# A change to a kernel

A Trainium2 kernel in Tile. Each change is traced through the code before it is run; then its result is given, and at the end why.

## The inputs

From the reference program:

~~~python
D_MODEL = 1024
BATCH = 1
SEQ = 512
DEPTH = 2
HEAD_DIM = 64
N_SB_HEADS = 12
SB_WIDTH = N_SB_HEADS * HEAD_DIM
N_MEM_HEADS = 4
MEM_WIDTH = N_MEM_HEADS * HEAD_DIM
MEM_TOKENS = 256
MIX_WIDTH = SB_WIDTH + MEM_WIDTH
POOL_WINDOWS = (2, 4, 8, 16)
N_POOL_GROUPS = len(POOL_WINDOWS)
POOL_WIDTH = SB_WIDTH
POOL_GROUP = POOL_WIDTH // N_POOL_GROUPS
D_FF = -(-8 * D_MODEL // (3 * 256)) * 256
SB_BLOCK = 128
N_A_LAYERS = DEPTH // 2
N_B_LAYERS = DEPTH - N_A_LAYERS
EPS = 1e-6
kernel_name = "yoco_pool_stickbreak_hybrid"
_drawn_inputs = setup_inputs
def setup_inputs(seed: int = 0) -> dict:
    key = jax.random.key(seed)
    ks = jax.random.split(key, 24)
    f32 = jnp.float32
    out_gain = (2.0 * DEPTH) ** -0.5
    def w(k, shape, fan_in, gain=1.0):
        return jax.random.normal(k, shape, f32) * (gain * fan_in ** -0.5)
    def g(k, shape):
        return 1.0 + 0.05 * jax.random.normal(k, shape, f32)
    na, nb = N_A_LAYERS, N_B_LAYERS
    return {
        "x": jax.random.normal(ks[0], (BATCH, SEQ, D_MODEL), f32),
        "mem": jax.random.normal(ks[1], (BATCH, MEM_TOKENS, D_MODEL), f32),
        "mem_norm": g(ks[2], (D_MODEL,)),
        "a_norm_mix": g(ks[3], (na, D_MODEL)),
        "a_w_in": w(ks[4], (na, D_MODEL, MIX_WIDTH), D_MODEL),
        "a_w_group": w(ks[5], (na, N_POOL_GROUPS, POOL_GROUP, POOL_GROUP), POOL_GROUP),
        "a_scale": g(ks[6], (na, POOL_WIDTH)),
        "a_w_mem_kv": w(ks[7], (na, D_MODEL, 2 * MEM_WIDTH), D_MODEL),
        "a_w_out": w(ks[8], (na, MIX_WIDTH, D_MODEL), MIX_WIDTH, out_gain),
        "a_norm_ffn": g(ks[9], (na, D_MODEL)),
        "a_w_gu": w(ks[10], (na, D_MODEL, 2 * D_FF), D_MODEL),
        "a_w_down": w(ks[11], (na, D_FF, D_MODEL), D_FF, out_gain),
        "kv_norm": g(ks[12], (D_MODEL,)),
        "w_kv": w(ks[13], (D_MODEL, 2 * SB_WIDTH), D_MODEL),
        "b_norm_mix": g(ks[14], (nb, D_MODEL)),
        "b_w_q": w(ks[15], (nb, D_MODEL, MIX_WIDTH), D_MODEL),
        "b_w_mem_kv": w(ks[16], (nb, D_MODEL, 2 * MEM_WIDTH), D_MODEL),
        "b_w_out": w(ks[17], (nb, MIX_WIDTH, D_MODEL), MIX_WIDTH, out_gain),
        "b_norm_ffn": g(ks[18], (nb, D_MODEL)),
        "b_w_gu": w(ks[19], (nb, D_MODEL, 2 * D_FF), D_MODEL),
        "b_w_down": w(ks[20], (nb, D_FF, D_MODEL), D_FF, out_gain),
        "final_norm": g(ks[21], (D_MODEL,)),
    }
def setup_inputs(seed=0):
    import zlib
    import numpy as np
    out = dict(_drawn_inputs(seed))
    spreads = {}
    factors = {'mem_norm': 8.0,
     'a_norm_mix': 3.14,
     'a_scale': 2.838,
     'a_norm_ffn': 2.81,
     'kv_norm': 4.167,
     'b_norm_mix': 8.0,
     'b_norm_ffn': 3.206}
    for name, (base, spread) in spreads.items():
        noise = np.random.default_rng([zlib.crc32(name.encode()), seed]).standard_normal(out[name].shape)
        drawn = base * np.exp(spread * noise) if base else spread * noise
        out[name] = __import__('jax').numpy.asarray(drawn.astype(out[name].dtype))
    for name, factor in factors.items():
        out[name] = (out[name] * factor).astype(out[name].dtype)
    return out
~~~

## The kernel

This version passes the check below.

~~~python
from contextlib import ExitStack
import numpy as np
import concourse.bass as bass
import concourse.tile as tile
from concourse import mybir
from concourse.masks import make_identity
from concourse._compat import with_exitstack
F32 = mybir.dt.float32
F32R = mybir.dt.float32r
AF = mybir.ActivationFunctionType
ALU = mybir.AluOpType
AX = mybir.AxisListType
PSUM = bass.MemoryType.PSUM
P = 128
S = 512
D = 1024
KD = D // P
M = 256
FF = 2816
NJ = FF // P
PARTS = [(0, 12), (12, 22)]
EPS = 1e-6
SCALE = 0.125
G_MEM, G_AMIX, G_AFFN, G_KV, G_BMIX, G_BFFN, G_FIN = range(7)
WINDOWS = (2, 4, 8, 16)
IN_GROUPS = [(3, 4, 5, 6), (0, 1, 2, 7)]
A_ORDER = (3, 4, 5, 6, 0, 1, 2, 7)
B_ORDER = (6, 7, 0, 1, 2, 3, 4, 5)
NSLOT = 64
NRAW = 5
QKV_GROUPS = [
    [("q", 6), ("q", 7), ("k", 0), ("q", 0)],
    [("k", 1), ("q", 1), ("k", 2), ("q", 2)],
    [("k", 3), ("q", 3), ("k", 4), ("q", 4)],
    [("k", 5), ("q", 5)],
]
class Net:
    def __init__(self, ctx, tc, a, out):
        self.ctx, self.tc, self.nc, self.a, self.out = ctx, tc, tc.nc, a, out
        nc = self.nc
        self.const = ctx.enter_context(tc.tile_pool(name="const", bufs=1))
        self.wp = ctx.enter_context(tc.tile_pool(name="wp", bufs=4))
        self.tp = ctx.enter_context(tc.tile_pool(name="tp", bufs=NSLOT))
        self.vp = ctx.enter_context(tc.tile_pool(name="vp", bufs=4))
        self.pp = ctx.enter_context(tc.tile_pool(name="pp", bufs=8, space=PSUM))
        self.gains = self.const.tile([P, 7 * KD + 6], F32, name="gains")
        nc.scalar.dma_start(self.gains, a["gains"])
        self.ident = self.const.tile([P, P], F32, name="ident")
        make_identity(nc, self.ident)
        self.ones = self.const.tile([P, 1], F32, name="ones")
        nc.gpsimd.memset(self.ones, 1.0)
        self.mhalf = self.const.tile([P, 4], F32, name="mhalf")
        nc.gpsimd.memset(self.mhalf, -0.5)
        self.xh = [None] * KD
        self.xl = [None] * KD
    def t(self, name, dtype=F32, cols=S):
        return self.tp.tile([P, cols], dtype, tag="t", name=name)
    def small(self, name, cols):
        return self.tp.tile([P, cols], F32, tag="small", name=name, bufs=12)
    def ps(self, name):
        return self.pp.tile([P, S], F32, tag="ps", name=name)
    def gain(self, g, k):
        return self.gains[:, g * KD + k:g * KD + k + 1]
    def ascale(self, n):
        return self.gains[:, 7 * KD + n:7 * KD + n + 1]
    def stream(self, name):
        w = self.a[name]
        nch, _, cb, cols = w.shape
        for c in range(nch):
            t = self.wp.tile([P, cb, cols], F32, tag="wraw", name=f"wr_{name}_{c}", bufs=NRAW)
            self.nc.sync.dma_start(t, w[c])
            for b in range(cb):
                yield t[:, b, :]
    def wsplit(self, w, k, gains=None):
        nc = self.nc
        cols = w.shape[-1]
        wh = self.wp.tile([P, cols], F32R, tag="wh", name="wh", bufs=4)
        wl = self.wp.tile([P, cols], F32R, tag="wl", name="wl", bufs=4)
        if gains is None:
            nc.scalar.copy(wh, w)
            nc.vector.tensor_tensor(out=wl, in0=w, in1=wh.bitcast(F32), op=ALU.subtract)
        else:
            for c0, c1, g in gains:
                nc.scalar.activation(wh[:, c0:c1], w[:, c0:c1], AF.Copy, scale=self.gain(g, k))
                nc.vector.scalar_tensor_tensor(
                    out=wl[:, c0:c1], in0=w[:, c0:c1], scalar=self.gain(g, k),
                    in1=wh.bitcast(F32)[:, c0:c1], op0=ALU.mult, op1=ALU.subtract)
        return wh, wl
    def split(self, src, name="sp"):
        cols = src.shape[-1]
        h = self.t(name + "h", F32R, cols)
        lo = self.t(name + "l", F32R, cols)
        self.nc.scalar.copy(h, src)
        self.nc.vector.tensor_tensor(out=lo, in0=src, in1=h.bitcast(F32), op=ALU.subtract)
        return h, lo
    def mm3(self, ps, wh, wl, xh, xl, first, last):
        mm = self.nc.tensor.matmul
        mm(ps, wh, xh, start=first, stop=False)
        mm(ps, wh, xl, start=False, stop=False)
        mm(ps, wl, xh, start=False, stop=last)
    def stat_add(self, st, src, eng):
        nc = self.nc
        sq = self.t("sq", F32, src.shape[-1])
        nc.scalar.activation(sq, src, AF.Square)
        if "acc" not in st:
            st["acc"] = sq
        else:
            eng.tensor_tensor(out=st["acc"], in0=st["acc"], in1=sq, op=ALU.add)
    def stat_end(self, st):
        nc = self.nc
        acc = st["acc"]
        width = acc.shape[-1]
        nt = width // P
        ps = self.ps("ps_ss")
        for t in range(nt):
            nc.tensor.matmul(ps[:, t:t + 1], acc[:, t * P:(t + 1) * P], self.ones, start=True, stop=True)
        var = self.small("var", nt)
        nc.vector.tensor_scalar(out=var, in0=ps[:, :nt], scalar1=1.0 / D, scalar2=EPS, op0=ALU.mult, op1=ALU.add)
        rs = self.small("rs", nt)
        nc.gpsimd.tensor_tensor(out=rs, in0=var, in1=self.mhalf[:, :nt], op=ALU.pow)
        bc = self.t("bc", F32, width)
        nc.vector.tensor_copy(bc.rearrange("p (t f) -> p t f", t=nt), rs.unsqueeze(2).broadcast_to([P, nt, P]))
        pb = self.ps("ps_bc")
        for t in range(nt):
            nc.tensor.transpose(pb[:, t * P:(t + 1) * P], bc[:, t * P:(t + 1) * P], self.ident)
        rb = self.t("rb", F32, width)
        nc.scalar.copy(rb, pb[:, :width])
        return rs, rb
    def new_x(self, n, src):
        self.xh[n], self.xl[n] = self.split(src, "x")
    def old_x(self, n, src):
        nc = self.nc
        x = self.t("x")
        nc.vector.tensor_tensor(out=x, in0=src, in1=self.xh[n].bitcast(F32), op=ALU.add)
        nc.vector.tensor_tensor(out=x, in0=x, in1=self.xl[n].bitcast(F32), op=ALU.add)
        return x
    def gemm(self, bricks, ks, rhs, nb, gains=None):
        ps = [self.ps("acc") for _ in range(nb)]
        for i, k in enumerate(ks):
            wh, wl = self.wsplit(next(bricks), k, gains)
            xh, xl = rhs(k)
            for n in range(nb):
                b = slice(n * P, (n + 1) * P)
                self.mm3(ps[n], wh[:, b], wl[:, b], xh, xl, i == 0, i == len(ks) - 1)
            yield ps
    def xr(self, k):
        return self.xh[k], self.xl[k]
    def ffn(self, name, gidx, x, st, final=False):
        nc = self.nc
        rb = None
        gu = self.stream(f"{name}_gu")
        dn = self.stream(f"{name}_down")
        nst = {}
        for pi, (j0, j1) in enumerate(PARTS):
            end = pi == len(PARTS) - 1
            hs = []
            for j in range(j0, j1, 2):
                for ps in self.gemm(gu, range(KD), self.xr, 4, [(0, 512, gidx)]):
                    if rb is None:
                        rb = self.stat_end(st)[1]
                for i in range(2):
                    g1 = self.t("g1")
                    nc.vector.tensor_tensor(out=g1, in0=ps[2 * i], in1=rb, op=ALU.mult)
                    u1 = self.t("u1")
                    nc.vector.tensor_tensor(out=u1, in0=ps[2 * i + 1], in1=rb, op=ALU.mult)
                    sg = self.t("sg")
                    nc.scalar.activation(sg, g1, AF.Sigmoid)
                    nc.gpsimd.tensor_tensor(out=u1, in0=g1, in1=u1, op=ALU.mult)
                    nc.vector.tensor_tensor(out=u1, in0=u1, in1=sg, op=ALU.mult)
                    hs.append(self.split(u1, "h"))
            for ng in range(2):
                for ps in self.gemm(dn, range(j1 - j0), lambda k: hs[k], 4):
                    pass
                for i in range(4):
                    n = 4 * ng + i
                    nc.vector.tensor_tensor(out=x[n], in0=ps[i], in1=x[n], op=ALU.add)
                    if end:
                        if not final:
                            self.new_x(n, x[n])
                        self.stat_add(nst, x[n], nc.vector if final else nc.gpsimd)
        if final:
            rb = self.stat_end(nst)[1]
            for n in range(KD):
                o = self.t("o")
                nc.vector.scalar_tensor_tensor(
                    out=o, in0=x[n], scalar=self.gain(G_FIN, n), in1=rb, op0=ALU.mult, op1=ALU.mult)
                nc.sync.dma_start(self.out[:, n, :], o)
        return nst
    def stack_q(self, qf):
        nc = self.nc
        out = []
        for par in range(2):
            r, o = par * 64, 64 - par * 64
            t = self.t("qs", F32R)
            nc.scalar.copy(t[r:r + 64], qf[r:r + 64])
            nc.vector.tensor_tensor(out=t[o:o + 64], in0=qf[r:r + 64], in1=t.bitcast(F32)[r:r + 64], op=ALU.subtract)
            out.append(t)
        return out
    def dup_k(self, kf):
        nc = self.nc
        n = kf.shape[-1]
        out = []
        for par in range(2):
            r, o = par * 64, 64 - par * 64
            if n == S:
                h, lo = self.t("kh", F32R), self.t("kl", F32R)
            else:
                hl = self.t("khl", F32R)
                h, lo = hl[:, :n], hl[:, n:]
            nc.scalar.copy(h[r:r + 64], kf[r:r + 64])
            nc.scalar.copy(h[o:o + 64], kf[r:r + 64])
            nc.vector.tensor_tensor(out=lo[r:r + 64], in0=kf[r:r + 64], in1=h.bitcast(F32)[r:r + 64], op=ALU.subtract)
            nc.scalar.copy(lo[o:o + 64], lo.bitcast(F32)[r:r + 64])
            out.append((h, lo))
        return out
    def stack_v(self, ps, nh, rs):
        nc = self.nc
        v = self.t("v4", F32R) if nh == 4 else self.vp.tile([P, nh * P], F32R, tag="v", name="v")
        v = v.rearrange("p (h d) -> p h d", h=nh)
        src = ps.rearrange("p (h d) -> p h d", h=nh)
        nc.scalar.activation(v[:, :, 0:64], src, AF.Copy, scale=rs)
        nc.vector.scalar_tensor_tensor(
            out=v[:, :, 64:128], in0=src, scalar=rs, in1=v.bitcast(F32)[:, :, 0:64], op0=ALU.mult, op1=ALU.subtract)
        return v
    def apply_v(self, blocks, v, widths, o, r):
        nc = self.nc
        av = self.ps("av")
        nkb = len(widths)
        at = [None] * nkb
        def use(kb):
            h, lo = at[kb]
            t0 = S - widths[kb]
            nc.tensor.matmul(av[:, t0:], v(kb), h, start=kb == 0, stop=False)
            nc.tensor.matmul(av[:, t0:], v(kb), lo, start=False, stop=kb == nkb - 1)
        for kb in range(nkb):
            w = widths[kb]
            tp = self.ps("tp")
            q0 = (S - w) // P
            for i in range(w // P):
                nc.tensor.transpose(tp[:, i * P:(i + 1) * P], blocks(q0 + i, kb), self.ident)
            at[kb] = self.split(tp[:, :w], "at")
            if kb:
                use(kb - 1)
            yield
        use(nkb - 1)
        yield
        tb = self.t("tb")
        nc.scalar.copy(tb[0:64], av[64:128])
        nc.vector.tensor_tensor(out=o[r:r + 64], in0=av[0:64], in1=tb[0:64], op=ALU.add)
        yield
    def mem_head(self, qs, kd, v, o, r):
        nc = self.nc
        kh, kl = kd
        pts = []
        for pr in range(2):
            pt = self.t("pt")
            pts.append(pt)
            z = self.ps("zm")
            for i in range(2):
                t = 2 * pr + i
                nc.tensor.matmul(z[:, i * M:(i + 1) * M], qs[:, t * P:(t + 1) * P], kh, start=True, stop=False)
                nc.tensor.matmul(z[:, i * M:(i + 1) * M], qs[:, t * P:(t + 1) * P], kl, start=False, stop=True)
            mx = self.small("mx", 2)
            nc.vector.tensor_reduce(out=mx, in_=z.rearrange("p (a m) -> p a m", a=2), axis=AX.X, op=ALU.max)
            nc.vector.tensor_scalar(out=mx, in0=mx, scalar1=-SCALE, scalar2=None, op0=ALU.mult)
            sm = self.small("sm", 2)
            for i in range(2):
                b = slice(i * M, (i + 1) * M)
                nc.scalar.activation(pt[:, b], z[:, b], AF.Exp, scale=SCALE, bias=mx[:, i:i + 1],
                                     accum_out=sm[:, i:i + 1])
            nc.vector.reciprocal(sm, sm)
            for i in range(2):
                b = slice(i * M, (i + 1) * M)
                nc.vector.tensor_scalar(out=pt[:, b], in0=pt[:, b], scalar1=sm[:, i:i + 1], scalar2=None, op0=ALU.mult)
            yield
        yield from self.apply_v(
            lambda t, kb: pts[t // 2][:, (t % 2) * M + kb * P:(t % 2) * M + (kb + 1) * P], v, [S, S], o, r)
    def sb_weights(self, qs, kd, at):
        nc = self.nc
        kh, kl = kd
        for qb in range(4):
            end = (qb + 1) * P
            d0 = qb * P
            z = self.ps("zs")
            q = qs[:, d0:end]
            nc.tensor.matmul(z[:, :end], q, kh[:, :end], start=True, stop=False)
            nc.tensor.matmul(z[:, :end], q, kl[:, :end], start=False, stop=True)
            be, nb = self.t("be"), self.t("nb")
            nc.scalar.activation(nb[:, :end], z[:, :end], AF.Sigmoid, scale=-SCALE)
            nc.scalar.activation(be[:, :end], z[:, :end], AF.Sigmoid, scale=SCALE)
            nc.gpsimd.affine_select(out=nb[:, d0:end], in_=nb[:, d0:end], pattern=[[-1, P]], base=0,
                                    channel_multiplier=1, compare_op=ALU.is_gt, fill=1.0)
            nc.gpsimd.affine_select(out=be[:, d0:end], in_=be[:, d0:end], pattern=[[-1, P]], base=0,
                                    channel_multiplier=1, compare_op=ALU.is_gt, fill=0.0)
            it = self.t("it")
            nc.vector.tensor_tensor_scan(out=it[:, :end][:, ::-1], data0=nb[:, :end][:, ::-1],
                                         data1=nb[:, :end][:, ::-1], initial=1.0, op0=ALU.mult, op1=ALU.bypass)
            nc.vector.tensor_tensor(out=be[:, :end - 1], in0=be[:, :end - 1], in1=it[:, 1:end], op=ALU.mult)
            at.append(be)
            yield
def weave(main, *sides, n=1):
    last = None
    for last in main:
        for _ in range(n):
            for side in sides:
                if next(side, 0) != 0:
                    break
    return last
def drain(g):
    for _ in g:
        pass
def lockstep(*gs):
    gs = list(gs)
    while gs:
        for g in list(gs):
            try:
                next(g)
            except StopIteration:
                gs.remove(g)
        yield
@with_exitstack
def trunk_kernel(ctx: ExitStack, tc: tile.TileContext, a, out):
    nc = tc.nc
    net = Net(ctx, tc, a, out)
    def mem_kv(name, mh, ml, rs, rb, res):
        bricks = net.stream(name)
        pk = [net.ps("acck") for _ in range(2)]
        pv = [net.ps("accv") for _ in range(2)]
        for k in range(KD):
            wh, wl = net.wsplit(next(bricks), k, [(0, 512, G_MEM)])
            for n in range(2):
                b = slice(n * P, (n + 1) * P)
                net.mm3(pk[n][:, :M], wh[:, b], wl[:, b], mh[k], ml[k], k == 0, k == KD - 1)
            for m in range(2):
                b = slice(m * P, (m + 1) * P)
                net.mm3(pv[m][:, :M], mh[k][:, b], ml[k][:, b], wh[:, M:], wl[:, M:], k == 0, k == KD - 1)
            yield
        kd = []
        for n in range(2):
            kf = net.t("kf", F32, M)
            nc.vector.tensor_tensor(out=kf, in0=pk[n][:, :M], in1=rb(), op=ALU.mult)
            kd += net.dup_k(kf)
        v = [net.stack_v(pv[m][:, :M], 4, rs()[:, m:m + 1]) for m in range(2)]
        res.append((kd, v))
        yield
    def mem_attn(qs, kv, mh, ml):
        kd, v = kv
        for n in range(2):
            o = net.t("om")
            for par in range(2):
                hd = 2 * n + par
                while qs[hd] is None:
                    yield
                yield from net.mem_head(qs[hd], kd[hd], lambda kb: v[kb][:, hd, :], o, par * 64)
            mh[6 + n], ml[6 + n] = net.split(o, "mix")
            yield
    mh, ml = [None] * KD, [None] * KD
    mix = lambda k: (mh[k], ml[k])
    memh, meml = [], []
    mst, kvs = {}, []
    mq = {}
    for k in range(0, KD, 2):
        m2 = net.t("memraw")
        nc.scalar.dma_start(m2.rearrange("p (k m) -> p k m", k=2), a["mem"][:, k:k + 2, :])
        h, lo = net.split(m2, "mem")
        for i in range(2):
            b = slice(i * M, (i + 1) * M)
            memh.append(h[:, b])
            meml.append(lo[:, b])
            net.stat_add(mst, m2[:, b], nc.gpsimd)
    def memstats():
        if "rb" not in mq:
            mq["rs"], mq["rb"] = net.stat_end(mst)
        return mq
    for name in ("a_mem", "b_mem"):
        for _ in mem_kv(name, memh, meml, lambda: mq["rs"], lambda: mq["rb"], kvs):
            memstats()
    st = {}
    for k in range(KD):
        x = net.t("x")
        nc.scalar.dma_start(x, a["x"][:, k, :])
        net.new_x(k, x)
        net.stat_add(st, x, nc.gpsimd)
    inv = net.const.tile([P, 16], F32, name="inv")
    nc.gpsimd.iota(inv, pattern=[[1, 16]], base=1, channel_multiplier=0, allow_small_or_imprecise_dtypes=True)
    nc.vector.reciprocal(inv, inv)
    win = net.stream("a_in")
    rb = None
    ph, pl = [None] * 6, [None] * 6
    qs = [None] * 4
    def pool_tile(n, ps):
        u = net.t("u")
        nc.vector.tensor_tensor(out=u, in0=ps, in1=rb, op=ALU.mult)
        rows = {}
        for half in range(2):
            rows.setdefault((n * P + half * 64) // 192, []).append(half)
        cur, sh = u, 1
        pf = net.t("pf")
        for gi, w in enumerate(WINDOWS):
            need = [h for g, hs in rows.items() if g >= gi for h in hs]
            if not need:
                break
            r0, r1 = min(need) * 64, (max(need) + 1) * 64
            nx = net.t("s")
            eng = nc.gpsimd if gi % 2 else nc.vector
            eng.tensor_tensor(out=nx[r0:r1, sh:], in0=cur[r0:r1, sh:], in1=cur[r0:r1, :S - sh], op=ALU.add)
            nc.vector.tensor_copy(nx[r0:r1, :sh], cur[r0:r1, :sh])
            if gi in rows:
                q0, q1 = min(rows[gi]) * 64, (max(rows[gi]) + 1) * 64
                e = w - 1
                nc.vector.scalar_tensor_tensor(out=pf[q0:q1, e:], in0=nx[q0:q1, e:], scalar=1.0 / w, in1=u[q0:q1, e:],
                                               op0=ALU.mult, op1=ALU.subtract)
                nc.vector.tensor_tensor(out=pf[q0:q1, :e], in0=nx[q0:q1, :e], in1=inv[q0:q1, :e], op=ALU.mult)
                nc.vector.tensor_tensor(out=pf[q0:q1, :e], in0=pf[q0:q1, :e], in1=u[q0:q1, :e], op=ALU.subtract)
            cur, sh = nx, w
        ph[n], pl[n] = net.split(pf, "pp")
    def mem_q(n, ps):
        qf = net.t("qf")
        nc.vector.tensor_tensor(out=qf, in0=ps, in1=rb, op=ALU.mult)
        qs[2 * n], qs[2 * n + 1] = net.stack_q(qf)
    wg = net.stream("a_group")
    def group(sg):
        ps = [net.ps("accg") for _ in range(3)]
        ins = {0: (0, 1), 1: (0, 1, 2), 2: (1, 2)}
        for i in range(3):
            wh, wl = net.wsplit(next(wg), 0)
            for o in range(3):
                if i in ins[o]:
                    b = slice(o * P, (o + 1) * P)
                    net.mm3(ps[o], wh[:, b], wl[:, b], ph[3 * sg + i], pl[3 * sg + i],
                            i == ins[o][0], i == ins[o][-1])
            yield
        for o in range(3):
            n = 3 * sg + o
            h, lo = net.t("mixh", F32R), net.t("mixl", F32R)
            nc.scalar.activation(h, ps[o], AF.Copy, scale=net.ascale(n))
            nc.vector.scalar_tensor_tensor(out=lo, in0=ps[o], scalar=net.ascale(n), in1=h.bitcast(F32),
                                           op0=ALU.mult, op1=ALU.subtract)
            mh[n], ml[n] = h, lo
        yield
    for ps in net.gemm(win, range(KD), net.xr, 4, [(0, 512, G_AMIX)]):
        if rb is None:
            rb = net.stat_end(st)[1]
    mem_q(0, ps[3])
    for i in range(3):
        pool_tile(3 + i, ps[i])
    ma = mem_attn(qs, kvs[0], mh, ml)
    ps = weave(net.gemm(win, range(KD), net.xr, 4, [(0, 512, G_AMIX)]), ma, n=1)
    mem_q(1, ps[3])
    for i in range(3):
        pool_tile(i, ps[i])
    weave(group(1), ma, n=2)
    weave(group(0), ma, n=2)
    st = {}
    wo = net.stream("a_out")
    x = [None] * KD
    for ng in range(2):
        g = net.gemm(wo, A_ORDER, mix, 4)
        if ng == 0:
            for k in A_ORDER:
                while mh[k] is None:
                    next(ma)
                ps = next(g)
                next(ma, None)
        for ps in g:
            pass
        for i in range(4):
            n = 4 * ng + i
            x[n] = net.old_x(n, ps[i])
        if ng == 1:
            for n in range(KD):
                net.new_x(n, x[n])
                net.stat_add(st, x[n], nc.gpsimd)
    st = net.ffn("a", G_AFFN, x, st)
    qst, kst = [None] * 16, [None] * 12
    qm = [None] * 4
    box = {}
    vt = {}
    mh, ml = [None] * KD, [None] * KD
    def qkv(gi):
        tiles = QKV_GROUPS[gi]
        gains = []
        for i, (t, _) in enumerate(tiles):
            g = G_KV if t == "k" else G_BMIX
            if gains and gains[-1][2] == g:
                gains[-1] = (gains[-1][0], (i + 1) * P, g)
            else:
                gains.append((i * P, (i + 1) * P, g))
        for ps in net.gemm(net.stream(f"b_qk{gi}"), range(KD), net.xr, len(tiles), gains):
            if "rb" not in box:
                box["rs"], box["rb"] = net.stat_end(st)
            yield
        for i, (t, n) in enumerate(tiles):
            f = net.t("qkf")
            nc.vector.tensor_tensor(out=f, in0=ps[i], in1=box["rb"], op=ALU.mult)
            if t == "k":
                kst[2 * n], kst[2 * n + 1] = net.dup_k(f)
            elif n < 6:
                qst[2 * n], qst[2 * n + 1] = net.stack_q(f)
            else:
                qm[2 * n - 12], qm[2 * n - 11] = net.stack_q(f)
            yield
    def vproj(half):
        ps = [net.ps("accv") for _ in range(4)]
        bricks = net.stream(f"b_v{half}")
        for k in range(KD):
            wh, wl = net.wsplit(next(bricks), k, [(0, 384, G_KV)])
            for t in range(4):
                b = slice(t * P, (t + 1) * P)
                net.mm3(ps[t][:, :384], net.xh[k][:, b], net.xl[k][:, b], wh, wl, k == 0, k == KD - 1)
            yield
        vt[half] = [net.stack_v(ps[t][:, :384], 6, box["rs"][:, t:t + 1]) for t in range(4)]
        yield
    def sb_apply(h, at, pair):
        while h // 6 not in vt:
            yield
        v = vt[h // 6]
        if h % 2 == 0:
            pair[h // 2] = net.t("ob")
        o = pair[h // 2]
        yield from net.apply_v(lambda qb, kb: at[qb][:, kb * P:(kb + 1) * P],
                               lambda kb: v[kb][:, h % 6, :], [512, 384, 256, 128], o, (h % 2) * 64)
        if h % 2:
            mh[h // 2], ml[h // 2] = net.split(o, "mix")
        yield
    def attention():
        pair = {}
        prev = None
        for h in range(12):
            while qst[h] is None or kst[h] is None:
                yield
            at = []
            gs = [net.sb_weights(qst[h], kst[h], at)]
            if prev is not None:
                gs.append(prev)
            yield from lockstep(*gs)
            prev = sb_apply(h, at, pair)
        yield from prev
    att = attention()
    drain(qkv(0))
    ma = mem_attn(qm, kvs[1], mh, ml)
    weave(qkv(1), ma, n=1)
    weave(vproj(0), ma, att)
    drain(ma)
    weave(qkv(2), att, n=2)
    weave(qkv(3), att, n=2)
    weave(vproj(1), att, n=2)
    st = {}
    wo = net.stream("b_out")
    x = [None] * KD
    for ng in range(2):
        g = net.gemm(wo, B_ORDER, mix, 4)
        if ng == 0:
            for k in B_ORDER:
                while mh[k] is None:
                    next(att)
                ps = next(g)
        for ps in g:
            pass
        for i in range(4):
            n = 4 * ng + i
            x[n] = net.old_x(n, ps[i])
            net.new_x(n, x[n])
            net.stat_add(st, x[n], nc.gpsimd)
    net.ffn("b", G_BFFN, x, st, final=True)
def _feature_major(x):
    x = np.asarray(x)[0]
    return np.ascontiguousarray(x.T.reshape(-1, P, x.shape[0]).transpose(1, 0, 2))
def _chunks(bricks, cb=2):
    b = np.stack(bricks)
    n, p, c = b.shape
    return np.ascontiguousarray(b.reshape(n // cb, cb, p, c).transpose(0, 2, 1, 3))
def _rows(w, k):
    return w[k * P:(k + 1) * P]
def _by_k(w, cols, ks=None):
    ks = range(w.shape[0] // P) if ks is None else ks
    return [_rows(w, k)[:, cols] for k in ks]
def kernel(**inputs):
    import concourse.bacc as bacc
    from concourse.bass_utils import run_bass_kernel_spmd
    w = {k: np.asarray(v) for k, v in inputs.items()}
    arr = {"x": _feature_major(w["x"]), "mem": _feature_major(w["mem"])}
    gains = [w["mem_norm"], w["a_norm_mix"][0], w["a_norm_ffn"][0], w["kv_norm"], w["b_norm_mix"][0],
             w["b_norm_ffn"][0], w["final_norm"], w["a_scale"][0]]
    arr["gains"] = np.ascontiguousarray(np.concatenate([g.reshape(-1, P).T for g in gains], axis=1))
    halves = [slice(0, 512), slice(512, 1024)]
    cols = [np.concatenate([np.arange(n * P, (n + 1) * P) for n in ns]) for ns in IN_GROUPS]
    arr["a_in"] = _chunks([b for c in cols for b in _by_k(w["a_w_in"][0], c)])
    arr["a_out"] = _chunks([b for c in halves for b in _by_k(w["a_w_out"][0], c, A_ORDER)])
    arr["b_out"] = _chunks([b for c in halves for b in _by_k(w["b_w_out"][0], c, B_ORDER)])
    for l in "ab":
        arr[f"{l}_mem"] = _chunks(_by_k(w[f"{l}_w_mem_kv"][0], slice(0, 512)))
        gu, dn = w[f"{l}_w_gu"][0], w[f"{l}_w_down"][0]
        bl = []
        for j in range(0, NJ, 2):
            cols = np.concatenate([np.arange(c, c + P) for c in (j * P, FF + j * P, (j + 1) * P, FF + (j + 1) * P)])
            bl += _by_k(gu, cols)
        arr[f"{l}_gu"] = _chunks(bl)
        bl = []
        for j0, j1 in PARTS:
            for c in halves:
                bl += _by_k(dn, c, range(j0, j1))
        arr[f"{l}_down"] = _chunks(bl)
    grp = np.zeros((2, 3 * P, 3 * P), w["a_w_group"].dtype)
    for g in range(4):
        b = slice((g % 2) * 192, (g % 2 + 1) * 192)
        grp[g // 2, b, b] = w["a_w_group"][0, g]
    arr["a_group"] = _chunks([grp[g, i * P:(i + 1) * P] for g in (1, 0) for i in range(3)], 3)
    for gi, tiles in enumerate(QKV_GROUPS):
        mats = [(w["w_kv"] if t == "k" else w["b_w_q"][0])[:, n * P:(n + 1) * P] for t, n in tiles]
        arr[f"b_qk{gi}"] = _chunks(_by_k(np.concatenate(mats, axis=1), slice(None)))
    for half in range(2):
        arr[f"b_v{half}"] = _chunks(_by_k(w["w_kv"], slice(768 + 384 * half, 768 + 384 * (half + 1))))
    nc = bacc.Bacc("TRN2", target_bir_lowering=False, num_devices=1)
    aps = {}
    feed = {}
    for k, v in arr.items():
        feed[f"in_{k}_dram"] = v
        aps[k] = nc.dram_tensor(f"in_{k}_dram", v.shape, mybir.dt.from_np(v.dtype), kind="ExternalInput").ap()
    out = nc.dram_tensor("out_0_dram", (P, KD, S), F32, kind="ExternalOutput").ap()
    with tile.TileContext(nc) as tc:
        trunk_kernel(tc, aps, out)
    r = run_bass_kernel_spmd(nc, [feed], core_ids=[0])
    y = r.results[0]["out_0_dram"]
    return np.ascontiguousarray(y.transpose(1, 0, 2).reshape(D, S).T)[None]
~~~

## The check

Each version is built for the chip and then run in the instruction-level simulator with its race detector on. The run must end, and the outputs must be finite and agree with the reference within bounds. A version can fail by a data race, a semaphore race, a deadlock, NaN or inf, wrong values, a read of memory that it has not written, or a refusal by the build. The simulator fills memory that was never written with NaN and refuses most reads of bytes that still belong to an earlier tile. Tile gives a tile its slot at its first write; tiles of one tag take their slots in the order in which the code first writes them, while other ready work may be reordered; a deadlock over slots is found when the kernel is built.

## Change 1, to the kernel above

~~~diff
--- before.py
+++ after.py
@@ -29,11 +29,14 @@
 NSLOT = 64
 NRAW = 5
 QKV_GROUPS = [
-    [("q", 6), ("q", 7), ("k", 0), ("q", 0)],
-    [("k", 1), ("q", 1), ("k", 2), ("q", 2)],
-    [("k", 3), ("q", 3), ("k", 4), ("q", 4)],
-    [("k", 5), ("q", 5)],
+    [("q", 6), ("q", 7)],
+    [("k", 0), ("q", 0), ("k", 1), ("q", 1)],
+    [("k", 2), ("q", 2), ("k", 3), ("q", 3)],
+    [("k", 4), ("q", 4), ("k", 5), ("q", 5)],
 ]
+NACC = 4
+RA = (1.0, 1.0, 1.0)
+B_PLAN = [(("g", 0), 0), (("g", 1), 1), (("v", 0), 1), (("g", 2), 1.4), (("g", 3), 1.4), (("v", 1), 1)]
 class Net:
     def __init__(self, ctx, tc, a, out):
         self.ctx, self.tc, self.nc, self.a, self.out = ctx, tc, tc.nc, a, out
@@ -42,7 +45,8 @@
         self.wp = ctx.enter_context(tc.tile_pool(name="wp", bufs=4))
         self.tp = ctx.enter_context(tc.tile_pool(name="tp", bufs=NSLOT))
         self.vp = ctx.enter_context(tc.tile_pool(name="vp", bufs=4))
-        self.pp = ctx.enter_context(tc.tile_pool(name="pp", bufs=8, space=PSUM))
+        self.pp = ctx.enter_context(tc.tile_pool(name="pp", bufs=1, space=PSUM))
+        self.turn = 0
         self.gains = self.const.tile([P, 7 * KD + 6], F32, name="gains")
         nc.scalar.dma_start(self.gains, a["gains"])
         self.ident = self.const.tile([P, P], F32, name="ident")
@@ -57,8 +61,11 @@
         return self.tp.tile([P, cols], dtype, tag="t", name=name)
     def small(self, name, cols):
         return self.tp.tile([P, cols], F32, tag="small", name=name, bufs=12)
-    def ps(self, name):
-        return self.pp.tile([P, S], F32, tag="ps", name=name)
+    def ps(self, name, tag="at"):
+        return self.pp.tile([P, S], F32, tag=tag, name=name, bufs=NACC if tag == "acc" else 8 - NACC)
+    def any_ps(self, name):
+        self.turn = (self.turn + 1) % 8
+        return self.ps(name, "acc" if self.turn < NACC else "at")
     def gain(self, g, k):
         return self.gains[:, g * KD + k:g * KD + k + 1]
     def ascale(self, n):
@@ -134,8 +141,8 @@
         nc.vector.tensor_tensor(out=x, in0=src, in1=self.xh[n].bitcast(F32), op=ALU.add)
         nc.vector.tensor_tensor(out=x, in0=x, in1=self.xl[n].bitcast(F32), op=ALU.add)
         return x
-    def gemm(self, bricks, ks, rhs, nb, gains=None):
-        ps = [self.ps("acc") for _ in range(nb)]
+    def gemm(self, bricks, ks, rhs, nb, gains=None, alone=False):
+        ps = [self.any_ps("acc") if alone else self.ps("acc", "acc") for _ in range(nb)]
         for i, k in enumerate(ks):
             wh, wl = self.wsplit(next(bricks), k, gains)
             xh, xl = rhs(k)
@@ -155,7 +162,7 @@
             end = pi == len(PARTS) - 1
             hs = []
             for j in range(j0, j1, 2):
-                for ps in self.gemm(gu, range(KD), self.xr, 4, [(0, 512, gidx)]):
+                for ps in self.gemm(gu, range(KD), self.xr, 4, [(0, 512, gidx)], True):
                     if rb is None:
                         rb = self.stat_end(st)[1]
                 for i in range(2):
@@ -169,7 +176,7 @@
                     nc.vector.tensor_tensor(out=u1, in0=u1, in1=sg, op=ALU.mult)
                     hs.append(self.split(u1, "h"))
             for ng in range(2):
-                for ps in self.gemm(dn, range(j1 - j0), lambda k: hs[k], 4):
+                for ps in self.gemm(dn, range(j1 - j0), lambda k: hs[k], 4, None, True):
                     pass
                 for i in range(4):
                     n = 4 * ng + i
@@ -222,86 +229,100 @@
         nc.vector.scalar_tensor_tensor(
             out=v[:, :, 64:128], in0=src, scalar=rs, in1=v.bitcast(F32)[:, :, 0:64], op0=ALU.mult, op1=ALU.subtract)
         return v
-    def apply_v(self, blocks, v, widths, o, r):
-        nc = self.nc
-        av = self.ps("av")
-        nkb = len(widths)
-        at = [None] * nkb
-        def use(kb):
-            h, lo = at[kb]
-            t0 = S - widths[kb]
-            nc.tensor.matmul(av[:, t0:], v(kb), h, start=kb == 0, stop=False)
-            nc.tensor.matmul(av[:, t0:], v(kb), lo, start=False, stop=kb == nkb - 1)
-        for kb in range(nkb):
-            w = widths[kb]
-            tp = self.ps("tp")
-            q0 = (S - w) // P
-            for i in range(w // P):
-                nc.tensor.transpose(tp[:, i * P:(i + 1) * P], blocks(q0 + i, kb), self.ident)
-            at[kb] = self.split(tp[:, :w], "at")
-            if kb:
-                use(kb - 1)
+    def transpose_block(self, blocks, q0):
+        nc = self.nc
+        tp = self.ps("tp")
+        for i, blk in enumerate(blocks):
+            nc.tensor.transpose(tp[:, i * P:(i + 1) * P], blk, self.ident)
+        return self.split(tp[:, :len(blocks) * P], "at")
+    def finish_head(self, av, o, r):
+        tb = self.t("tb")
+        self.nc.scalar.copy(tb[0:64], av[64:128])
+        self.nc.vector.tensor_tensor(out=o[r:r + 64], in0=av[0:64], in1=tb[0:64], op=ALU.add)
+    def mem_weights(self, qs, kd, pr):
+        nc = self.nc
+        kh, kl = kd
+        pt = self.t("pt")
+        z = self.ps("zm")
+        for i in range(2):
+            t = 2 * pr + i
+            nc.tensor.matmul(z[:, i * M:(i + 1) * M], qs[:, t * P:(t + 1) * P], kh, start=True, stop=False)
+            nc.tensor.matmul(z[:, i * M:(i + 1) * M], qs[:, t * P:(t + 1) * P], kl, start=False, stop=True)
+        mx = self.small("mx", 2)
+        nc.vector.tensor_reduce(out=mx, in_=z.rearrange("p (a m) -> p a m", a=2), axis=AX.X, op=ALU.max)
+        nc.vector.tensor_scalar(out=mx, in0=mx, scalar1=-SCALE, scalar2=None, op0=ALU.mult)
+        sm = self.small("sm", 2)
+        for i in range(2):
+            b = slice(i * M, (i + 1) * M)
+            nc.scalar.activation(pt[:, b], z[:, b], AF.Exp, scale=SCALE, bias=mx[:, i:i + 1],
+                                 accum_out=sm[:, i:i + 1])
+        nc.vector.reciprocal(sm, sm)
+        for i in range(2):
+            b = slice(i * M, (i + 1) * M)
+            nc.vector.tensor_scalar(out=pt[:, b], in0=pt[:, b], scalar1=sm[:, i:i + 1], scalar2=None, op0=ALU.mult)
+        return pt
+    def sb_weights(self, qs, kd, qb):
+        nc = self.nc
+        kh, kl = kd
+        end = (qb + 1) * P
+        d0 = qb * P
+        z = self.ps("zs")
+        q = qs[:, d0:end]
+        nc.tensor.matmul(z[:, :end], q, kh[:, :end], start=True, stop=False)
+        nc.tensor.matmul(z[:, :end], q, kl[:, :end], start=False, stop=True)
+        be, nb = self.t("be"), self.t("nb")
+        nc.scalar.activation(nb[:, :end], z[:, :end], AF.Sigmoid, scale=-SCALE)
+        nc.scalar.activation(be[:, :end], z[:, :end], AF.Sigmoid, scale=SCALE)
+        nc.gpsimd.affine_select(out=nb[:, d0:end], in_=nb[:, d0:end], pattern=[[-1, P]], base=0,
+                                channel_multiplier=1, compare_op=ALU.is_gt, fill=1.0)
+        nc.gpsimd.affine_select(out=be[:, d0:end], in_=be[:, d0:end], pattern=[[-1, P]], base=0,
+                                channel_multiplier=1, compare_op=ALU.is_gt, fill=0.0)
+        it = self.t("it")
+        nc.vector.tensor_tensor_scan(out=it[:, :end][:, ::-1], data0=nb[:, :end][:, ::-1],
+                                     data1=nb[:, :end][:, ::-1], initial=1.0, op0=ALU.mult, op1=ALU.bypass)
+        nc.vector.tensor_tensor(out=be[:, :end - 1], in0=be[:, :end - 1], in1=it[:, 1:end], op=ALU.mult)
+        return be
+    def heads(self, nh, nu, lag, ready, weights, nkb, blocks, v, vready, done):
+        wts, avs, ats = {}, {}, {}
+        q = []
+        def weigh(h, i):
+            while not ready(h):
+                yield
+            wts[h, i] = weights(h, i)
+        def turn(h, kb):
+            ats[h, kb] = self.transpose_block(blocks(wts, h, kb), kb)
+        def apply(h, kb):
+            while not vready(h):
+                yield
+            hi, lo = ats.pop((h, kb))
+            if kb == 0:
+                avs[h] = self.ps("av")
+            w = hi.shape[-1]
+            av = avs[h]
+            vv = v(h, kb)
+            self.nc.tensor.matmul(av[:, S - w:], vv, hi, start=kb == 0, stop=False)
+            self.nc.tensor.matmul(av[:, S - w:], vv, lo, start=False, stop=kb == nkb - 1)
+        total = nh * max(nu, nkb) + lag + 3
+        per = max(nu, nkb)
+        for s in range(total):
+            h, i = divmod(s, per)
+            if h < nh and i < nu:
+                yield from weigh(h, i)
+            h, i = divmod(s - lag, per)
+            if 0 <= h < nh and i < nkb:
+                turn(h, i)
+            h, i = divmod(s - lag - 1, per)
+            if 0 <= h < nh and i < nkb:
+                yield from apply(h, i)
+                if i == nkb - 1:
+                    done(h, avs.pop(h))
             yield
-        use(nkb - 1)
-        yield
-        tb = self.t("tb")
-        nc.scalar.copy(tb[0:64], av[64:128])
-        nc.vector.tensor_tensor(out=o[r:r + 64], in0=av[0:64], in1=tb[0:64], op=ALU.add)
-        yield
-    def mem_head(self, qs, kd, v, o, r):
-        nc = self.nc
-        kh, kl = kd
-        pts = []
-        for pr in range(2):
-            pt = self.t("pt")
-            pts.append(pt)
-            z = self.ps("zm")
-            for i in range(2):
-                t = 2 * pr + i
-                nc.tensor.matmul(z[:, i * M:(i + 1) * M], qs[:, t * P:(t + 1) * P], kh, start=True, stop=False)
-                nc.tensor.matmul(z[:, i * M:(i + 1) * M], qs[:, t * P:(t + 1) * P], kl, start=False, stop=True)
-            mx = self.small("mx", 2)
-            nc.vector.tensor_reduce(out=mx, in_=z.rearrange("p (a m) -> p a m", a=2), axis=AX.X, op=ALU.max)
-            nc.vector.tensor_scalar(out=mx, in0=mx, scalar1=-SCALE, scalar2=None, op0=ALU.mult)
-            sm = self.small("sm", 2)
-            for i in range(2):
-                b = slice(i * M, (i + 1) * M)
-                nc.scalar.activation(pt[:, b], z[:, b], AF.Exp, scale=SCALE, bias=mx[:, i:i + 1],
-                                     accum_out=sm[:, i:i + 1])
-            nc.vector.reciprocal(sm, sm)
-            for i in range(2):
-                b = slice(i * M, (i + 1) * M)
-                nc.vector.tensor_scalar(out=pt[:, b], in0=pt[:, b], scalar1=sm[:, i:i + 1], scalar2=None, op0=ALU.mult)
-            yield
-        yield from self.apply_v(
-            lambda t, kb: pts[t // 2][:, (t % 2) * M + kb * P:(t % 2) * M + (kb + 1) * P], v, [S, S], o, r)
-    def sb_weights(self, qs, kd, at):
-        nc = self.nc
-        kh, kl = kd
-        for qb in range(4):
-            end = (qb + 1) * P
-            d0 = qb * P
-            z = self.ps("zs")
-            q = qs[:, d0:end]
-            nc.tensor.matmul(z[:, :end], q, kh[:, :end], start=True, stop=False)
-            nc.tensor.matmul(z[:, :end], q, kl[:, :end], start=False, stop=True)
-            be, nb = self.t("be"), self.t("nb")
-            nc.scalar.activation(nb[:, :end], z[:, :end], AF.Sigmoid, scale=-SCALE)
-            nc.scalar.activation(be[:, :end], z[:, :end], AF.Sigmoid, scale=SCALE)
-            nc.gpsimd.affine_select(out=nb[:, d0:end], in_=nb[:, d0:end], pattern=[[-1, P]], base=0,
-                                    channel_multiplier=1, compare_op=ALU.is_gt, fill=1.0)
-            nc.gpsimd.affine_select(out=be[:, d0:end], in_=be[:, d0:end], pattern=[[-1, P]], base=0,
-                                    channel_multiplier=1, compare_op=ALU.is_gt, fill=0.0)
-            it = self.t("it")
-            nc.vector.tensor_tensor_scan(out=it[:, :end][:, ::-1], data0=nb[:, :end][:, ::-1],
-                                         data1=nb[:, :end][:, ::-1], initial=1.0, op0=ALU.mult, op1=ALU.bypass)
-            nc.vector.tensor_tensor(out=be[:, :end - 1], in0=be[:, :end - 1], in1=it[:, 1:end], op=ALU.mult)
-            at.append(be)
-            yield
-def weave(main, *sides, n=1):
-    last = None
+def weave(main, *sides, n=1.0):
+    last, due = None, 0.0
     for last in main:
-        for _ in range(n):
+        due += n
+        while due >= 1.0:
+            due -= 1.0
             for side in sides:
                 if next(side, 0) != 0:
                     break
@@ -309,23 +330,14 @@
 def drain(g):
     for _ in g:
         pass
-def lockstep(*gs):
-    gs = list(gs)
-    while gs:
-        for g in list(gs):
-            try:
-                next(g)
-            except StopIteration:
-                gs.remove(g)
-        yield
 @with_exitstack
 def trunk_kernel(ctx: ExitStack, tc: tile.TileContext, a, out):
     nc = tc.nc
     net = Net(ctx, tc, a, out)
     def mem_kv(name, mh, ml, rs, rb, res):
         bricks = net.stream(name)
-        pk = [net.ps("acck") for _ in range(2)]
-        pv = [net.ps("accv") for _ in range(2)]
+        pk = [net.ps("acck", "acc") for _ in range(2)]
+        pv = [net.ps("accv", "acc") for _ in range(2)]
         for k in range(KD):
             wh, wl = net.wsplit(next(bricks), k, [(0, 512, G_MEM)])
             for n in range(2):
@@ -345,42 +357,26 @@
         yield
     def mem_attn(qs, kv, mh, ml):
         kd, v = kv
-        for n in range(2):
-            o = net.t("om")
-            for par in range(2):
-                hd = 2 * n + par
-                while qs[hd] is None:
-                    yield
-                yield from net.mem_head(qs[hd], kd[hd], lambda kb: v[kb][:, hd, :], o, par * 64)
-            mh[6 + n], ml[6 + n] = net.split(o, "mix")
-            yield
+        o = {}
+        def done(h, av):
+            if h % 2 == 0:
+                o[h // 2] = net.t("om")
+            net.finish_head(av, o[h // 2], (h % 2) * 64)
+            if h % 2:
+                mh[6 + h // 2], ml[6 + h // 2] = net.split(o[h // 2], "mix")
+        def blocks(w, h, kb):
+            return [w[h, t // 2][:, (t % 2) * M + kb * P:(t % 2) * M + (kb + 1) * P] for t in range(4)]
+        return net.heads(4, 2, 3, lambda h: qs[h] is not None, lambda h, i: net.mem_weights(qs[h], kd[h], i),
+                         2, blocks, lambda h, kb: v[kb][:, h, :], lambda h: True, done)
     mh, ml = [None] * KD, [None] * KD
     mix = lambda k: (mh[k], ml[k])
-    memh, meml = [], []
-    mst, kvs = {}, []
-    mq = {}
-    for k in range(0, KD, 2):
-        m2 = net.t("memraw")
-        nc.scalar.dma_start(m2.rearrange("p (k m) -> p k m", k=2), a["mem"][:, k:k + 2, :])
-        h, lo = net.split(m2, "mem")
-        for i in range(2):
-            b = slice(i * M, (i + 1) * M)
-            memh.append(h[:, b])
-            meml.append(lo[:, b])
-            net.stat_add(mst, m2[:, b], nc.gpsimd)
-    def memstats():
-        if "rb" not in mq:
-            mq["rs"], mq["rb"] = net.stat_end(mst)
-        return mq
-    for name in ("a_mem", "b_mem"):
-        for _ in mem_kv(name, memh, meml, lambda: mq["rs"], lambda: mq["rb"], kvs):
-            memstats()
     st = {}
-    for k in range(KD):
+    def load_x(k):
         x = net.t("x")
-        nc.scalar.dma_start(x, a["x"][:, k, :])
+        nc.sync.dma_start(x, a["x"][:, k, :])
         net.new_x(k, x)
         net.stat_add(st, x, nc.gpsimd)
+        return net.xr(k)
     inv = net.const.tile([P, 16], F32, name="inv")
     nc.gpsimd.iota(inv, pattern=[[1, 16]], base=1, channel_multiplier=0, allow_small_or_imprecise_dtypes=True)
     nc.vector.reciprocal(inv, inv)
@@ -420,7 +416,7 @@
         qs[2 * n], qs[2 * n + 1] = net.stack_q(qf)
     wg = net.stream("a_group")
     def group(sg):
-        ps = [net.ps("accg") for _ in range(3)]
+        ps = [net.ps("accg", "acc") for _ in range(3)]
         ins = {0: (0, 1), 1: (0, 1, 2), 2: (1, 2)}
         for i in range(3):
             wh, wl = net.wsplit(next(wg), 0)
@@ -438,19 +434,37 @@
                                            op0=ALU.mult, op1=ALU.subtract)
             mh[n], ml[n] = h, lo
         yield
-    for ps in net.gemm(win, range(KD), net.xr, 4, [(0, 512, G_AMIX)]):
-        if rb is None:
-            rb = net.stat_end(st)[1]
+    for ps in net.gemm(win, range(KD), load_x, 4, [(0, 512, G_AMIX)]):
+        pass
+    rb = net.stat_end(st)[1]
     mem_q(0, ps[3])
     for i in range(3):
         pool_tile(3 + i, ps[i])
-    ma = mem_attn(qs, kvs[0], mh, ml)
-    ps = weave(net.gemm(win, range(KD), net.xr, 4, [(0, 512, G_AMIX)]), ma, n=1)
+    memh, meml = [], []
+    mst, kvs = {}, []
+    mq = {}
+    def load_mem(k):
+        m2 = net.t("memraw")
+        nc.sync.dma_start(m2.rearrange("p (k m) -> p k m", k=2), a["mem"][:, k:k + 2, :])
+        h, lo = net.split(m2, "mem")
+        for i in range(2):
+            b = slice(i * M, (i + 1) * M)
+            memh.append(h[:, b])
+            meml.append(lo[:, b])
+            net.stat_add(mst, m2[:, b], nc.gpsimd)
+    for k, ps in enumerate(net.gemm(win, range(KD), net.xr, 4, [(0, 512, G_AMIX)])):
+        if k % 2:
+            load_mem(k - 1)
     mem_q(1, ps[3])
+    for _ in mem_kv("a_mem", memh, meml, lambda: mq["rs"], lambda: mq["rb"], kvs):
+        if not mq:
+            mq["rs"], mq["rb"] = net.stat_end(mst)
     for i in range(3):
         pool_tile(i, ps[i])
-    weave(group(1), ma, n=2)
-    weave(group(0), ma, n=2)
+    ma = mem_attn(qs, kvs[0], mh, ml)
+    weave(mem_kv("b_mem", memh, meml, lambda: mq["rs"], lambda: mq["rb"], kvs), ma, n=RA[0])
+    weave(group(1), ma, n=RA[1])
+    weave(group(0), ma, n=RA[2])
     st = {}
     wo = net.stream("a_out")
     x = [None] * KD
@@ -467,10 +481,8 @@
         for i in range(4):
             n = 4 * ng + i
             x[n] = net.old_x(n, ps[i])
-        if ng == 1:
-            for n in range(KD):
-                net.new_x(n, x[n])
-                net.stat_add(st, x[n], nc.gpsimd)
+            net.new_x(n, x[n])
+            net.stat_add(st, x[n], nc.gpsimd)
     st = net.ffn("a", G_AFFN, x, st)
     qst, kst = [None] * 16, [None] * 12
     qm = [None] * 4
@@ -501,7 +513,7 @@
                 qm[2 * n - 12], qm[2 * n - 11] = net.stack_q(f)
             yield
     def vproj(half):
-        ps = [net.ps("accv") for _ in range(4)]
+        ps = [net.ps("accv", "acc") for _ in range(4)]
         bricks = net.stream(f"b_v{half}")
         for k in range(KD):
             wh, wl = net.wsplit(next(bricks), k, [(0, 384, G_KV)])
@@ -511,40 +523,24 @@
             yield
         vt[half] = [net.stack_v(ps[t][:, :384], 6, box["rs"][:, t:t + 1]) for t in range(4)]
         yield
-    def sb_apply(h, at, pair):
-        while h // 6 not in vt:
-            yield
-        v = vt[h // 6]
-        if h % 2 == 0:
-            pair[h // 2] = net.t("ob")
-        o = pair[h // 2]
-        yield from net.apply_v(lambda qb, kb: at[qb][:, kb * P:(kb + 1) * P],
-                               lambda kb: v[kb][:, h % 6, :], [512, 384, 256, 128], o, (h % 2) * 64)
-        if h % 2:
-            mh[h // 2], ml[h // 2] = net.split(o, "mix")
-        yield
     def attention():
-        pair = {}
-        prev = None
-        for h in range(12):
-            while qst[h] is None or kst[h] is None:
-                yield
-            at = []
-            gs = [net.sb_weights(qst[h], kst[h], at)]
-            if prev is not None:
-                gs.append(prev)
-            yield from lockstep(*gs)
-            prev = sb_apply(h, at, pair)
-        yield from prev
+        o = {}
+        def done(h, av):
+            if h % 2 == 0:
+                o[h // 2] = net.t("ob")
+            net.finish_head(av, o[h // 2], (h % 2) * 64)
+            if h % 2:
+                mh[h // 2], ml[h // 2] = net.split(o[h // 2], "mix")
+        def blocks(w, h, kb):
+            return [w[h, qb][:, kb * P:(kb + 1) * P] for qb in range(kb, 4)]
+        return net.heads(12, 4, 5, lambda h: qst[h] is not None and kst[h] is not None,
+                         lambda h, i: net.sb_weights(qst[h], kst[h], i), 4, blocks,
+                         lambda h, kb: vt[h // 6][kb][:, h % 6, :], lambda h: h // 6 in vt, done)
     att = attention()
-    drain(qkv(0))
     ma = mem_attn(qm, kvs[1], mh, ml)
-    weave(qkv(1), ma, n=1)
-    weave(vproj(0), ma, att)
-    drain(ma)
-    weave(qkv(2), att, n=2)
-    weave(qkv(3), att, n=2)
-    weave(vproj(1), att, n=2)
+    for step, n in B_PLAN:
+        g = vproj(step[1]) if step[0] == "v" else qkv(step[1])
+        weave(g, ma, att, n=n)
     st = {}
     wo = net.stream("b_out")
     x = [None] * KD
~~~

### Trace

1. The hunks, in order.
- `QKV_GROUPS` becomes groups of 2, 4, 4, 4 tiles; `NACC`, `RA` and `B_PLAN` are new.
- PSUM pool: one tag "ps" with 8 slots becomes "acc" with `NACC` = 4 and "at" with 8 - 4 = 4; `any_ps` alternates between them through `turn`.
- `gemm` takes "acc", or `any_ps` when `alone`; `ffn` passes True twice.
- `apply_v`/`mem_head`/old `sb_weights` give way to `transpose_block`, `finish_head`, `mem_weights`, `sb_weights`, `heads`; z, tp and av all use "at".
- `weave` takes fractional n; `lockstep` goes.
- `mem_kv`, `group` and `vproj` take their banks from "acc".
- `mem_attn` and `attention` are built on `heads`.
- x is loaded inside the first `a_in` gemm, mem inside the second; both on the sync queue. `mem_kv("a_mem")` now sits between `mem_q(1, ps[3])` and the last three `pool_tile` calls; `b_mem` is woven with `ma`.
- `new_x` and `stat_add` of the a_out pass move out of the `if ng == 1` branch into the `for i in range(4)` loop; part B runs from `B_PLAN`.

2. Groups. `b_qk0` now has 256 columns, so its stream tile is [128, 2, 256] under "wraw", smaller than the tag's 512 columns. Gains for group 0: both tiles are "q", merged into (0, 256, G_BMIX). Group 1 is k, q, k, q: four ranges of 128 columns. All of q0..q7 and k0..k5 still occur once, and the host packs from the same list.

3. PSUM total: 4 + 4 banks of 2 KiB is 8 banks. Each tile is 512 fp32, one bank, so space is met exactly. `any_ps`: turn runs 1, 2, 3 (acc), 4, 5, 6, 7 (at), 0 (acc). The first ffn gemm takes 3 acc and 1 at; `stat_end` inside it needs ps_ss and ps_bc from "at", and 1 + 2 is under 4. Next gemm: 3 at, 1 acc. No shortage there.

4. `heads` for mem: per = 2, lag = 3, total = 4*2 + 3 + 3 = 14. s = 0 weighs (0,0); s = 3 turns (0,0), after both `wts[0,0]` and `wts[0,1]` exist (s = 0, 1); s = 4 applies (0,0); s = 11 applies (3,1) and calls `done(3)`, which sets mh[7]. 11 is inside 14. For sb: lag 5, per 4; turn (0,0) at s = 5 reads wts[0,0..3] written at s = 0..3; the last apply is s = 47 + 6 = 53 of 56. Every read follows its write.

5. Banks in `heads`: is more than one av open at once? apply(h, 3) ends with `done(h, avs.pop(h))` and the next head's av is first written one step later. z, tp and av fit in 4, and z and tp are drained into "t" tiles. Accumulation: kb = 0 has w = 512 and start=True, the later narrower blocks start=False, so start clears the bank's written-bits once before the rest; the Trainium skill's PSUM page describes that clearing as covering the whole bank in the quadrants written. Sound.

6. `weave` with sides: `next(side, 0) != 0` is true for a yielded None, so `ma` is served until it ends, then `att`. g0 has n = 0, so `qm` is set before any use. v0 finds `vt` unset, and `apply` yields until `h // 6 in vt`. No read of a missing key.

7. Part A, first gemm. `load_x(k)` is called as rhs, after `wsplit`, and returns `net.xr(k)` set just before. All four "acc" slots are taken by accumulators. `rb` is made by `stat_end(st)` after the loop, with banks from "at". `mem_q(0, ps[3])` and `pool_tile(3 + i, ps[i])` then read all four, so the acc slots come back.

8. Part A, second gemm: `for k, ps in enumerate(net.gemm(win, ..., 4, ...))` first-writes four more acc tiles, A0..A3, filling all four slots. At odd k, `load_mem(k - 1)` runs for 0, 2, 4, 6, filling eight entries of memh/meml. After the loop `mem_q(1, ps[3])` reads A3 into qf; A3's slot can be released. A0, A1 and A2 have had no reader yet.

9. Next in code: `for _ in mem_kv("a_mem", ...)`. It requests `pk = [net.ps("acck", "acc") for _ in range(2)]` and `pv = [net.ps("accv", "acc") for _ in range(2)]`: four tiles of the same tag. First writes at k = 0, in order: pk[0], pk[1], pv[0], pv[1]. pk[0] takes A3's slot. pk[1] finds slots held by A0, A1, A2. Question: can any of these be released? Their only readers are in `for i in range(3): pool_tile(i, ps[i])`, which follows the whole of `mem_kv`, through `nc.vector.tensor_tensor(out=u, in0=ps, in1=rb, op=ALU.mult)`.

10. Could the reordering of ready work save it by taking that multiply early? Its inputs A0 and rb are ready. But its output u is `net.t("u")`, tag "t", and tiles of one tag are first written in code order. Earlier "t" tiles in code include, at the end of `mem_kv`, `kf = net.t("kf", F32, M)` for n = 0 and n = 1, then khl and v4. So u cannot be first-written before kf of n = 1.

11. kf of n = 1 is `tensor_tensor(out=kf, in0=pk[1][:, :M], ...)`. It needs pk[1] complete, which needs pk[1]'s slot. The ring closes: pk[1] needs a slot from A0..A2; A0 is released only after u is written; u follows kf(1) in tag "t"; kf(1) reads pk[1]. Even if pk[0]'s matmuls were all pulled ahead and kf(0) drained pk[0], one slot would go to pk[1], so this escape needs testing.

12. That escape: with pk[0]'s slot recycled, pk[1] could be served, but then pv[0] and pv[1] also come before u: kf(0) must be drained first, which needs pk[0]'s eight matmul rounds, k = 0..7, each with its own `wh`/`wl` from `wsplit`. Those tags have bufs=4, and each wh is also read by the pk[1] and pv matmuls of the same k (`wh[:, b]`, `wh[:, M:]`). At k = 0 wh cannot be released while pk[1] has no slot; wh of k = 4 is the fifth tile and finds none. pk[0] therefore never completes, and the ring stands without relying on PE order. The earlier step's closing is thus confirmed by the weight slots.

13. Remaining places, briefly. `weave(mem_kv("b_mem"), ma)` comes after the pool tiles, when acc is free, and `ma` uses only "at". `group` asks for 3 acc after b_mem's are drained by kf and v4. a_out's moved `new_x(n, x[n])` follows all gemm reads of its own half, and ng = 1 reads `mix`, not xh. `finish_head` copies partitions 64 to 128 into tb[0:64], then adds PSUM av[0:64] with SBUF tb: one PSUM input, legal for VectorE.

14. Weighing: everything but step 9 closes. The shortage there depends on no timing: 3 banks are held by A0..A2, one is left, and four are wanted before A0's first reader may be placed. It is a cycle over slots, so it should be found at build, before any value is computed. The forecast is a deadlock.

Verdict before the run: it deadlocks (chance of passing: 4 in 100).

### Result

The version deadlocked.

~~~text
DeadlockException: Deadlock detected!
Tile wh_670 (needed by I-672, InstActivation from kernel.py::91) is waiting for a slot of tag 'wh' (without tag= or offset=, a tile's tag is its name) of pool 'wp' (bufs=4); all of that tag's slots are held by wh_588, wh_618, wh_636, wh_652.
Tile wr_b_mem_3_1046 (needed by I-1047, InstDMACopy from kernel.py::78) is waiting for a slot of tag 'wraw' of pool 'wp' (bufs=5); all of that tag's slots are held by wr_a_mem_2_668, wr_a_mem_3_702, wr_b_mem_0_818, wr_b_mem_1_882, wr_b_mem_2_955.
Tile acck_583 (needed by I-595, InstMatmult from kernel.py::105) is waiting for a slot of tag 'acc' of pool 'pp' (bufs=4); all of that tag's slots are held by acc_387, acc_388, acc_389, acck_582.
If the tiles on a line above must be live at the same time, raise bufs= for their tag or give some of them another tag.
  line 617, in kernel: with tile.TileContext(nc) as tc:
~~~

## Trying a fix

Step 9 found this fault. `acck_583` is its pk[1]; `acc_387`, `acc_388` and `acc_389` are the unread A0, A1, A2, and `acck_582` is pk[0]. The `wh_670` line is step 12's weight shortage, and the `wraw` line is streaming backed up behind it.

~~~diff
--- before.py
+++ after.py
@@ -457,9 +457,9 @@
             load_mem(k - 1)
     mem_q(1, ps[3])
+    for i in range(3):
+        pool_tile(i, ps[i])
     for _ in mem_kv("a_mem", memh, meml, lambda: mq["rs"], lambda: mq["rb"], kvs):
         if not mq:
             mq["rs"], mq["rb"] = net.stat_end(mst)
-    for i in range(3):
-        pool_tile(i, ps[i])
     ma = mem_attn(qs, kvs[0], mh, ml)
     weave(mem_kv("b_mem", memh, meml, lambda: mq["rs"], lambda: mq["rb"], kvs), ma, n=RA[0])
~~~

All four accumulators of the second `a_in` gemm now have their readers before `mem_kv` first writes its four, so the "acc" slots return. The pool outputs live longer in tag "t": about 47 long-lived tiles when `b_mem` is woven with `ma`, roughly 61 with the attention temporaries, against 64. The "v" tag holds as well, since heads 0 to 5 are applied before `vt[1]` is written. That narrow margin, and values never computed so far, are the remaining risk. Chance of passing: 84 in 100.

The patched version passed the check.

The pass confirms that reading the three pool accumulators before `mem_kv("a_mem")` clears the slot cycle and that no second fault lay behind it for this check; the patched version was not run on a chip. It cures the fault and keeps the rest of the change. It gives up only the place of the `a_mem` projection ahead of the last three `pool_tile` calls. The estimated 61 tiles in tag "t" were not measured.

## Why change 1 failed

The rule that decides the case is the check's slot order: first writes within a tag keep code order, and a reader can free a slot only once its own output tile has a place. Before the change, both `mem_kv` calls ran ahead of the `a_in` gemms, and the `pool_tile` calls came directly after `mem_q(1, ps[3])`, with all eight banks in one tag.

On a chip. The build stops while the instructions are being ordered, so no program exists and nothing reaches a chip.

The trace in hindsight. Steps 9, 10 and 12 decided it, and they hold. Step 9 found the bank shortage, step 10 showed why the reader cannot move up, and step 12 closed the escape that step 11 had left open. The trace did not mention the `wraw` line, a consequence of the same stop. The patched version passes, so in this check no second fault showed in the places that steps 2 to 8 and 13 had closed.

To carry over. When a shared tag is split into smaller ones, or a phase is moved between the writes of some tiles and their readers, count the slots of that tag still unread at the new phase's first writes. Then check whether those readers' own output tiles queue, by tag order, behind tiles of the phase that waits.
